# A change to a kernel

A Trainium2 kernel in raw Bass. Each change is traced through the code before it is run; then its result is given, and at the end why.

## The inputs

From the reference program:

~~~python
D_MODEL = 1024
BATCH = 1
SEQ = 512
DEPTH = 2
N_MIXERS = 2
S5_GROUP = 16
S5_GROUPS = D_MODEL // S5_GROUP
S5_STATE = 64
N_HEADS = 16
HEAD_DIM = D_MODEL // N_HEADS
IDX_HEADS = 8
IDX_DIM = 64
TOPK_MAX = 256
Q_BLOCK = 128
ROPE_THETA = 10000.0
D_FF = ((8 * D_MODEL // 3 + 255) // 256) * 256
N_S5 = (DEPTH + 1) // 2
N_DSA = DEPTH // 2
DSA_PROJ = 3 * D_MODEL + IDX_HEADS * IDX_DIM + IDX_DIM + IDX_HEADS
EPS = 1e-6
DEPTH_2 = 1
HEAD_DIM_2 = 64
MEM_LEN = 256
NORM_EPS = 1e-6
NEG = -1e30
SCALE = HEAD_DIM_2 ** -0.5
A_HEADS = 4
A_CONFIGS = ((128, 1), (512, 4), (2048, 16))
B_HEADS = 4
SB_BLOCK = 128
C_HEADS = 4
C_KV_HEADS = 2
C_WINDOW = 128
D_HEADS = 4
MOBA_BLOCK = 256
MOBA_TOPK = 3
MOBA_QCHUNK = 16
BAND_BLOCK = 128
REL_BUCKETS = 32
REL_MAX_DIST = 2048
A_BIAS_LO = 0
C_BIAS_LO = A_HEADS
D_BIAS_LO = A_HEADS + C_HEADS
REL_HEADS = A_HEADS + C_HEADS + D_HEADS
X_HEADS = 4
X_HEAD_DIM = 64
X_W = X_HEADS * X_HEAD_DIM
X_SCALE = X_HEAD_DIM ** -0.5
def setup_inputs(seed=0):
    out = dict(first_inputs(seed))
    for name, value in second_inputs(seed + 1).items():
        if name != "x":
            out[name + "_2"] = value
    return out
def setup_inputs(seed=0):
    import zlib
    import numpy as np
    out = dict(_drawn_inputs(seed))
    spreads = {}
    factors = {'s5_lambda_re': 8.0,
     'dsa_q_norm': 8.0,
     'dsa_k_norm': 8.0,
     'g_mix_2': 3.471,
     'g_group_2': 4.552,
     'sinks_2': 8.0,
     'g_cross_2': 8.0,
     'g_mem_2': 8.0,
     'g_mlp_2': 4.118,
     'g_final_2': 2.745}
    for name, (base, spread) in spreads.items():
        noise = np.random.default_rng([zlib.crc32(name.encode()), seed]).standard_normal(out[name].shape)
        drawn = base * np.exp(spread * noise) if base else spread * noise
        out[name] = jnp.asarray(drawn.astype(out[name].dtype))
    for name, factor in factors.items():
        out[name] = (out[name] * factor).astype(out[name].dtype)
    return out
~~~

## The kernel

This version passes the check below. Parts that the changes do not touch are left out, as marked.

~~~python
from collections import namedtuple
from contextlib import ExitStack
import numpy as np
import concourse.bass as bass
from concourse import mybir
F32 = mybir.dt.float32
F32R = mybir.dt.float32r
I32 = mybir.dt.int32
ALU = mybir.AluOpType
ACT = mybir.ActivationFunctionType
AX = mybir.AxisListType
P = 128
S = 512
# ... lines 14 to 46 left out
Part = namedtuple("Part", "pairs widths ends first last")
def packed(packs):
    units = []
    for p, blocks in enumerate(packs):
        off = 0
        for block in blocks:
            units += [Unit(*u, p, half, off) for half, u in enumerate(block)]
            off += block[0][1].shape[1]
    of = [[t for t, u in enumerate(units) if u.pack == p] for p in range(len(packs))]
    tiles = range(1 + max(u.tile for u in units))
    return units, Part(of, [sum(units[t].k.shape[1] for t in ts if units[t].half == 0) for ts in of], [ts[-1] + 1 for ts in of],
                       [min(u.pack for u in units if u.tile == g) for g in tiles], [max(u.pack for u in units if u.tile == g) for g in tiles])
# ... lines 59 to 66 left out
def shape_constants():
    f = np.float32
    row, col = np.arange(P)[:, None], np.arange(P)[None, :]
    masks = np.stack([np.where(col <= row, 0, -NEG), col >= row, col < row], 1).astype(f)
# ... lines 71 to 115 left out
X_SOFT = 6 * KT
X_XQ = X_SOFT + 6
# ... lines 118 to 154 left out
def program(nc, w, out):
    with ExitStack() as ctx:
        def sem(name):
            return ctx.enter_context(nc.semaphore(name))
# ... lines 159 to 161 left out
        xT_hi = fixed("xT_hi", [P, KT, S], F32R)
# ... lines 163 to 201 left out
        region_at = {n: nc.lookup_mloc(t).addr for n, t in (
            ("arena", arena), ("spare", spare), ("x_hi", xT_hi), ("x_lo", xT_lo), ("w_hi", w_hi), ("w_lo", w_lo), ("raw", raw),
# ... lines 204 to 303 left out
        squares = [place(f"squares{n}", where, at * KB, [P, S]) for n, (where, at) in enumerate((
# ... lines 305 to 334 left out
        turned, x_hi_done, x_lo_done = sem("turned"), sem("x_hi_done"), sem("x_lo_done")
# ... lines 336 to 340 left out
        const_set, ld_rot, ld_masks = sem("const_set"), sem("ld_rot"), sem("ld_masks")
        s5_sq, s5_rstd, s5_u, s5_ut, s5_ut_sb = sem("s5_sq"), sem("s5_rstd"), sem("s5_u"), sem("s5_ut"), sem("s5_ut_sb")
        s5_pw, s5_pw_is, s5_ang, s5_sin = sem("s5_pw"), sem("s5_pw_is"), sem("s5_ang"), sem("s5_sin")
        s5_outa, s5_inw, s5_dec, s5_skip = sem("s5_outa"), sem("s5_inw"), sem("s5_dec"), sem("s5_skip")
        s5_turns, s5_cos, s5_cross, s5_grow, ld_dt, ld_kvv = (
            sem("s5_turns"), sem("s5_cos"), sem("s5_cross"), sem("s5_grow"), sem("ld_dt"), sem("ld_kvv"))
        s5_tab = [sem(f"s5_tab{n}") for n in range(TABS)]
        s5_lag, s5_lag_sb, s5_zero = sem("s5_lag"), sem("s5_lag_sb"), sem("s5_zero")
        s5_taps = [sem("s5_taps0"), sem("s5_taps1")]
        s5_int, s5_int_sb, s5_v, s5_rot, s5_w, s5_cz, s5_x, s5_x_sb, s5_y, s5_gelu = (
            sem("s5_int"), sem("s5_int_sb"), sem("s5_v"), sem("s5_rot"), sem("s5_w"), sem("s5_cz"), sem("s5_x"), sem("s5_x_sb"),
            sem("s5_y"), sem("s5_gelu"))
        x_final = sem("x_final")
        ld_qk, qk_tables = sem("ld_qk"), sem("qk_tables")
        head_sq_done, head_sin, head_added, head_rstd, head_done, q_rstd, key_scaled = (
            sem("head_sq_done"), sem("head_sin"), sem("head_added"), sem("head_rstd"), sem("head_done"), sem("q_rstd"), sem("key_scaled"))
        head_t, head_t_sb, key_cos = sem("head_t"), sem("head_t_sb"), sem("key_cos")
        ki_squared, key_sum = sem("ki_squared"), sem("key_sum")
        ki_sq, ki_rs, ki_done, ki_t, ki_t_sb = sem("ki_sq"), sem("ki_rs"), sem("ki_done"), sem("ki_t"), sem("ki_t_sb")
# ... lines 360 to 366 stand in the diff
        ld_bias, bias_row, bias_row_sb, bias_out, ld_bias_t = (
            sem("ld_bias"), sem("bias_row"), sem("bias_row_sb"), sem("bias_out"), sem("ld_bias_t"))
        grp_sum, grp_row, grp_sq, grp_rstd = sem("grp_sum"), sem("grp_row"), sem("grp_sq"), sem("grp_rstd")
        ld_mem, mem_sq, mem_rstd, ld_last = sem("ld_mem"), sem("mem_sq"), sem("mem_rstd"), sem("ld_last")
        mem_scale, mem_t, mem_t_sb, ld_kvw, kv_done, kv_sb, kv_out, ld_kv = (
            sem("mem_scale"), sem("mem_t"), sem("mem_t_sb"), sem("ld_kvw"), sem("kv_done"), sem("kv_sb"), sem("kv_out"), sem("ld_kv"))
        xq_sb = sem("xq_sb")
        block = ctx.enter_context(nc.Block())
        def f32(ap):
            return ap.bitcast(F32)
        def dsa_block(hp, b):
            mask = masks[:, 0, :] if b == 0 else chosen[:, BLK[b]:BLK[b] + P * (b + 1)]
            return [(qT[:, hp, P * b:P * b + P], kT[:, hp, 0:P * (b + 1)], mask, [v_dsa[:, k, HD * h:HD * h + HD] for k in range(b + 1)],
                     q_ss[:, b, h:h + 1], P * b, None, hp) for h in (2 * hp, 2 * hp + 1)]
        dsa_units, DSA_PART = packed(pack_order([[dsa_block(hp, b) for b in range(TB)] for hp in range(NH // 2)], True))
        def dsa_columns(x, g):
            return x[:, g, :], PS[:, 6 + g % 2, :]
        HYBRID = {"a": (0, 2, 0, v_ab, 0), "b": (4, 6, None, v_ab, 256), "c": (8, 10, 4, v_cd, 0), "d": (12, 14, 8, v_cd, 128)}
        def hybrid_block(group, hp, b):
            q_at, k_at, rel, v, v_at = HYBRID[group]
            first = max(0, b - 1) if group == "c" else 0
            block = []
            for i in range(2):
                h = KV_ORDER[2 * hp + i] if group == "c" else 2 * hp + i
                k_tile = 0 if group == "c" else hp
                v_cols = v_at + HD * (i if group == "c" else h)
                block.append((hqk[:, q_at + hp, P * b:P * b + P], hqk[:, k_at + k_tile, P * first:P * (b + 1)],
                              None if rel is None else bias[:, rel + h, 0:P * (b + 1 - first)][:, ::-1],
                              [v[:, k, v_cols:v_cols + HD] for k in range(first, b + 1)], -1.0, P * b, h if group == "c" else None,
                              2 * "acdb".index(group) + hp))
            return block
        def hybrid_blocks(group):
            return [[hybrid_block(group, hp, b) for b in range(TB)] for hp in range(2)]
        soft_units, SOFT_PART = packed(pack_order(hybrid_blocks("a")) + [[x[b], x[b + 2]] for x in hybrid_blocks("c") for b in range(2)]
# ... lines 401 to 406 stand in the diff
            return gains[:, 8 * KT + k:8 * KT + k + 1]
        def mem_block(hp, b):
            return [(qxT[:, hp, P * b:P * b + P], kxT[:, hp, :], None, [vx[:, m, HD * h:HD * h + HD] for m in range(2)], None, P * b, None, hp)
                    for h in (2 * hp, 2 * hp + 1)]
        mem_units, MEM_PART = packed([[mem_block(hp, b), mem_block(hp, b + 1)] for hp in range(2) for b in (0, 2)])
        def mem_columns(x, g):
            return x[:, g, :], PS[:, 6 + g, :]
        DSA_UNIT, SOFT_UNIT, MEM_UNIT = 0, 64, 112
        PARTS = {DSA_UNIT: DSA_PART, SOFT_UNIT: SOFT_PART, MEM_UNIT: MEM_PART}
        PACK_AT = {DSA_UNIT: 0, SOFT_UNIT: len(DSA_PART.pairs), MEM_UNIT: len(DSA_PART.pairs) + len(SOFT_PART.pairs)}
        def dots_of(u0, u):
            bank = 2 * ((u.pack + (u0 == MEM_UNIT)) % 2) + u.half
            return PS[:, bank, u.off:u.off + u.k.shape[1]]
        def probs_of(u, ring):
            return probs[:, (2 * u.pack + u.half) % ring, u.off:u.off + u.k.shape[1]]
        def turns_until(j0):
            return j0 - (KT if j0 > 3 * KT else 0) - (6 if j0 > X_SOFT else 0) - (2 if j0 > X_MEM else 0)
        HOUT_STEPS = [(j, s, tb, i) for j in range(2) for s in range(2) for i in range(2) for tb in range(TB)]
        HOUT_GROUPS, HOUT_BANKS = ((0, 2), (1, 3)), (0, 1, 2, 3, 4, 6, 7, 5)
# ... lines 426 to 432 left out
        def head_slot(name):
            return DSA_SLOT + 3 + 2 * HEADS.index(name)
        def head_panel(name):
            return DSA_PANEL + 2 + HEADS.index(name)
# ... lines 437 to 439 left out
        def _(sp):
# ... lines 441 to 478 left out
            for j in range(4):
                for k in range(0, KT, 4):
# ... lines 481 to 483 left out
                    if g == 0:
# ... lines 485 to 491 left out
                        for b in range(NB):
# ... lines 493 to 497 left out
                            elif b >= 2:
# ... lines 499 to 614 left out
        def _(pool):
            steps = [0]
            def link(ins):
                ins.then_inc(p_step, 1)
                steps[0] += 1
                pool.wait_ge(p_step, steps[0])
# ... lines 621 to 649 left out
            def split_run(g0, n):
                for g in range(g0, g0 + n):
                    if g < SLOTS:
# ... lines 653 to 657 left out
                        pool.tensor_tensor(w_lo[:, g % 2, cols], raw[:, r % 2, cols], f32(w_hi[:, g % 2, cols]), ALU.subtract).then_inc(w_split, 1)
            def dn_split(cc, i):
                for half in range(DN_HALF):
                    hi, lo = dn_w(cc, i, half)
                    pool.wait_ge(dn_hi, 14 * cc + 2 * i + half + 1)
                    pool.tensor_tensor(lo, dn_raw_of(cc, dn_part(cc, half), *DN_QUARTER[dn_order(cc)[i]]), f32(hi),
                                       ALU.subtract).then_inc(dn_lo_pool, 1)
# ... lines 665 to 744 left out
            for name in HEADS[:5]:
                g, panel = head_slot(name), head_panel(name)
                if name == "v0":
                    query_rstd(0)
                    query_rstd(1)
                split_run(g + 2, 1)
                for tb in range(TB):
                    if tb == 2 and name != "k1":
                        split_run(g + 3, 1)
                    if name[0] == "q":
                        head_add(TB * (1 + int(name[1])) + tb)
                    if name[0] == "k":
                        n = TB * int(name[1]) + tb
                        if name == "k0":
                            head_add(3 * TB + n)
                        key_rstd(n, panel, tb)
                    if name == "v0" and tb >= 2:
                        query_rstd(tb)
# ... lines 763 to 770 stand in the diff
                            c = slice(e % STATS - 1, e % STATS + 1)
                            pool.wait_ge(col_prob, u0 + e + 1)
                            link(pool.tensor_tensor(row_sum[:, c], row_sum[:, c], sink_e[:, c], ALU.add))
                            pool.tensor_tensor(inv_sum[:, c], row_sum[:, c], minus_one[:, 0:1].broadcast_to([P, 2]), ALU.pow).then_inc(col_inv, 2)
                        continue
                    pool.wait_ge(col_prob, u0 + e + 1)
                    pool.tensor_tensor(inv_sum[:, c], row_sum[:, c], minus_one[:, 0:1], ALU.pow).then_inc(col_inv, 1)
            split_run(WO_SLOT, 1)
            invert_columns(dsa_units, DSA_UNIT)
            split_run(WO_SLOT + 1, 3)
            norm_rstd(2)
            split_run(WO_SLOT + 5, 1)
            ffn_split(1)
            split_run(HIN_SLOT + 2, HOUT_SLOT - HIN_SLOT - 1)
            invert_columns(soft_units, SOFT_UNIT)
            split_run(HOUT_SLOT + 1, 1)
            pool.wait_ge(grp_sq, 1)
            rsqrt(rstd[:, 16:32], ssq[:, 16:32], 16, 1.0 / 256).then_inc(grp_rstd, 1)
            split_run(HOUT_SLOT + 2, 3)
# ... lines 790 to 798 left out
        def _(act):
# ... lines 800 to 806 left out
            def link(ins):
                ins.then_inc(a_step, 1)
                steps[0] += 1
                act.wait_ge(a_step, steps[0])
# ... lines 811 to 925 left out
            def turn_hi(j0, n, gain=None, width=S, dst=xT_hi, view=None, banks=4, k0=0, order=range(KT), at=0):
                for n_th in range(k0, n):
                    k = order[n_th]
                    act.wait_ge(turned, turns_until(j0) + n_th + 1)
                    o, i = dst[:, k, 0:width], PS[:, (k + at) % banks, 0:width]
                    if view:
                        o, i = view(dst, k), turned_rows_of(PS, k)
                    act.activation(o, i, ACT.Copy, scale=1.0 if gain is None else gains[:, gain * KT + k:gain * KT + k + 1]).then_inc(x_hi_done, 1)
# ... lines 934 to 957 left out
            def half_hi(j0, gain, banks, i):
                act.wait_ge(turned, turns_until(j0) + i + 1)
                for q in range(2):
                    k, half = 2 * (i % 4) + q, slice(256 * (i // 4), 256 * (i // 4) + 256)
                    ins = act.activation(xT_hi[:, k, half], PS[:, banks[i], 256 * q:256 * q + 256], ACT.Copy,
                                         scale=gains[:, gain * KT + k:gain * KT + k + 1])
                ins.then_inc(x_hi_done, 1)
# ... lines 965 to 978 left out
            turn_hi(0, 2, view=chunk_view)
            gelu(NB - 2)
            states_out(NB - 1)
            turn_hi(0, 4, view=chunk_view, k0=2)
            gelu(NB - 1)
            turn_hi(0, 6, view=chunk_view, k0=4)
            round_run(1, 1)
            turn_hi(0, KT, view=chunk_view, k0=6)
# ... lines 987 to 1048 left out
            def last_odd(cc, h):
                hi, e = hs_of(cc)[0][:, DN_PAIRS[cc] - 1, :, :], DN_TAILS.index(cc)
# ... lines 1051 to 1065 left out
            def ffn_act(layer):
                g0, t0, c0 = FFN_SLOT[layer], FFN_TILE[layer], FFN_CHUNK[layer]
                last = c0 + FFN_DN - 1
                for j in range(FT):
# ... lines 1070 to 1084 left out
                    elif j % 2:
# ... lines 1086 to 1123 left out
            def head_square(name, tb):
                n = TB * ("q0", "q1", "k0", "k1").index(name) + tb
# ... lines 1126 to 1209 left out
            def sink_exponents(units, u0, pack):
                ts = PARTS[u0].pairs[pack]
                act.wait_ge(col_max, u0 + ts[-1] + 1)
                for t in ts[0:2]:
                    c = slice(t % STATS, t % STATS + 3, 2)
                    act.activation(sink_e[:, c], neg_max[:, c], ACT.Exp, bias=sinks[:, units[t].sink:units[t].sink + 1])
            def exponent(units, u0, t, ring):
                c = slice(t % STATS, t % STATS + 1)
                p = probs_of(units[t], ring)
                act.wait_ge(col_max, u0 + (PARTS[u0].ends[units[t].pack] if units[t].mask is None else t + 1))
                if units[t].mask is None:
                    act.activation(p, dots_of(u0, units[t]), ACT.Exp, bias=neg_max[:, c], accum_out=row_sum[:, c]).then_inc(col_prob, 1)
                else:
                    act.activation(p, p, ACT.Exp, bias=neg_max[:, c], scale=-1.0, accum_out=row_sum[:, c]).then_inc(col_prob, 1)
            def columns_act(units, u0, columns, ring=8, gained=False, ahead=0):
                part, at = PARTS[u0], PACK_AT[u0]
                n = len(part.pairs)
                def turned_copy(p):
                    cols, s = part.widths[p], 2 * (p % 2)
                    act.wait_ge(col_turn, 2 * (at + p) + 2)
                    if p >= 2:
                        act.wait_ge(col_pv, at + p - 1)
                    act.activation(probs_t[:, s:s + 2, 0:cols], PS[:, 4:6, 0:cols], ACT.Copy).then_inc(col_turn_sb, 1)
# ... lines 1233 to 1239 stand in the diff
                        act.activation(o, i, ACT.Copy).then_inc(x_hi_done, 1)
                for p in range(n + 4):
                    if p >= n and p - 4 in part.last:
                        columns_hi(part.last.index(p - 4))
                    if 0 <= p - 2 < n:
                        turned_copy(p - 2)
                    if ahead <= p < n:
                        if units[part.pairs[p][0]].sink is not None:
                            sink_exponents(units, u0, p)
                        for t in part.pairs[p]:
                            exponent(units, u0, t, ring)
                    if p < n and p - 4 in part.last:
                        columns_hi(part.last.index(p - 4))
            values_out("v1", 0, 2)
            exponent(dsa_units, DSA_UNIT, 0, 8)
            exponent(dsa_units, DSA_UNIT, 1, 8)
            values_out("v1", 2, 3)
            exponent(dsa_units, DSA_UNIT, 2, 8)
            exponent(dsa_units, DSA_UNIT, 3, 8)
# ... lines 1259 to 1305 left out
            def stick_after(h):
# ... lines 1307 to 1311 left out
                elif 0 <= (h - 3) // 2 < NB:
# ... lines 1313 to 1330 left out
            for name, (h, _) in WOVEN.items():
# ... lines 1332 to 1337 left out
                elif name == "ck":
# ... lines 1339 to 1358 left out
            for t in range(4):
                exponent(soft_units, SOFT_UNIT, t, 6)
            panel_out(VCD_PANEL, VCD_SLOT + 1, v_cd, 384)
            columns_act(soft_units, SOFT_UNIT, soft_columns, 6, True, 1)
# ... lines 1363 to 1424 left out
        def _(dve):
            steps = [0]
            def link(ins):
                ins.then_inc(v_step, 1)
                steps[0] += 1
                dve.wait_ge(v_step, steps[0])
            def pt(i):
                return small[:, i, :]
            tt, ts, stt = dve.tensor_tensor, dve.tensor_scalar, dve.scalar_tensor_tensor
# ... lines 1434 to 1437 left out
            def exp_small(dst, x, a, b, c):
                link(ts(a, x, 88.0, -87.0, ALU.min, ALU.max))
                link(ts(b.bitcast(I32), a, 1.4426950408889634, None, ALU.mult))
                link(dve.tensor_copy(c, b.bitcast(I32)))
                link(stt(a, c, -0.693359375, a, ALU.mult, ALU.add))
                link(stt(a, c, 2.12194440e-4, a, ALU.mult, ALU.add))
                link(ts(b.bitcast(I32), c, 127.0, 8388608.0, ALU.add, ALU.mult))
                link(ts(c, a, 1.0 / 5040, None, ALU.mult))
                for f in (720, 120, 24, 6, 2, 1):
                    link(stt(c, c, 1.0 / f, a, ALU.add, ALU.mult))
                link(stt(dst, c, 1.0, b, ALU.add, ALU.mult))
# ... lines 1449 to 1455 left out
            link(ts(pt(5).bitcast(I32), pt(9), 0.15915494309189535, None, ALU.mult))
            link(dve.tensor_copy(pt(6), pt(5).bitcast(I32)))
            link(stt(pt(9), pt(6), -6.28125, pt(9), ALU.mult, ALU.add))
            link(stt(pt(9), pt(6), -1.9353071795864769e-3, pt(9), ALU.mult, ALU.add))
            ts(pt(11), pt(9), 3.1415925, -3.1415925, ALU.min, ALU.max).then_inc(s5_ang, 1)
            cycles = CH / (2 * np.pi)
            dve.wait_ge(s5_ang, 1)
            link(ts(pt(10), pt(11), cycles, None, ALU.mult))
            ts(pt(0).bitcast(I32), pt(11), cycles, None, ALU.mult)
            dve.wait_ge(s5_sin, 2)
            link(tt(pt(14), pt(13), pt(13), ALU.mult))
            link(ts(pt(14), pt(14), -2.0, 1.0, ALU.mult, ALU.add))
# ... lines 1468 to 1471 left out
            link(ts(pt(5), pw_r[:, :, 1], -1.0, None, ALU.add))
# ... lines 1473 to 1478 left out
            link(tt(pt(16), pt(16), pt(17), ALU.subtract))
            link(tt(pt(16), pt(16), pt(4), ALU.mult))
            link(ts(pt(15), pt(15), sign[:, 0:1], None, ALU.mult))
# ... lines 1482 to 1486 left out
            link(tt(b_n[:, :, :], bar[:, 0, :, :], bar[:, 1, :, :], ALU.subtract))
# ... lines 1488 to 1491 left out
            def powers(lo, n, e):
# ... lines 1493 to 1495 left out
                link(tt(pw_r[:, :, lo + e:lo + e + n], p[:, 0, :, :], p[:, 1, :, :], ALU.subtract))
# ... lines 1497 to 1501 left out
            for side in range(2):
                rows, gs = slice(GP * side, GP * side + GP), slice(G // 2 * side, G // 2 * side + G // 2)
                link(stt(small[rows, 13, 0:G // 2], small[rows, 0, gs].bitcast(I32), -1.0, small[rows, 10, gs], ALU.mult, ALU.add))
            def chunk_turns():
# ... lines 1506 to 1508 left out
                link(ts(turns_i[:, :, :], turns[:, :, :], 1.0, None, ALU.mult))
                tt(turns[:, :, :], turns[:, :, :], turns_i[:, :, :], ALU.subtract).then_inc(s5_turns, 1)
# ... lines 1511 to 1567 left out
                tt(seed[:, :, 1:NC], z[:, :, 0:NC - 1], tab_c[:, gs, 0:NC - 1], ALU.mult)
                tt(sz[:, :, 1:NC], z[:, :, 0:NC - 1], tab_s[:, gs, 0:NC - 1], ALU.mult).then_inc(s5_cz, 1)
            dve.wait_ge(s5_pw, 1)
            chunk_turns()
            input_map(0)
            dve.wait_ge(ld_c, 16 * 2)
            output_map(0)
            input_map(1)
            dve.wait_ge(kv_done, 2)
            link(dve.memset(sz[:, :, 0:1], 0.0))
            for b in range(NB):
                rotate_in(b)
                if b == 0:
                    output_map(1)
                if b + 2 < NB:
                    input_map(b + 2)
                scan_chunks(b)
                if b + 2 < NB:
                    output_map(b + 2)
# ... lines 1587 to 1593 stand in the diff
                        tt(o, i, h, ALU.subtract).then_inc(x_lo_done, 1)
                    else:
                        s = 1.0 if gain is None else gains[:, gain * KT + k:gain * KT + k + 1]
                        stt(o, i, s, h, ALU.mult, ALU.subtract).then_inc(x_lo_done, 1)
            dve.wait_ge(kv_out, 16)
            dve.wait_ge(s5_y, NB - 1)
            turn_lo(0, KT, view=chunk_view)
            def norm_row(n, tb):
                dve.wait_ge(row_rstd, TB * n + tb + 1)
                if n == 6:
                    dve.wait_ge(ld_last, 16)
                    stt(x_out[:, tb, :], x_res[:, tb, :], rstd[:, tb:tb + 1], g_last[:, :], ALU.mult, ALU.mult).then_inc(x_final, 1)
                    return
                ts(x_n[:, tb, 0:512], x_res[:, tb, 0:512], rstd[:, tb:tb + 1], None, ALU.mult).then_inc(norm_left, 1)
            def norm_after(n, tb):
                if tb >= 1:
                    norm_row(n, tb - 1)
# ... lines 1611 to 1617 stand in the diff
                              f32(xT_hi[:, k, half]), ALU.mult, ALU.subtract)
                ins.then_inc(x_lo_done, 1)
            def first_split(g):
                r = raw_of(g)
                dve.wait_ge(w_rounded, r + 1)
                dve.wait_ge(w_split, r)
                tt(w_lo[:, g % 2, :], raw[:, r % 2, :], f32(w_hi[:, g % 2, :]), ALU.subtract).then_inc(w_split, 1)
            def norm_halves(n, add, j0, gain, banks):
                first_split(FIRST_SLOTS[n])
                add(0)
                add(1)
                norm_row(n, 0)
                add(2)
                norm_row(n, 1)
                norm_row(n, 2)
                half_lo(j0, gain, banks, 0)
                add(3)
                for i in range(1, 4):
                    half_lo(j0, gain, banks, i)
# ... lines 1637 to 1663 left out
            def pair_sums(cc, m, h):
# ... lines 1665 to 1669 left out
                tt(h_sum[:, 2, :], h[:, 0, 0:256], h[:, 0, 256:512], ALU.subtract)
                dve.wait_ge(v_step, steps[0])
                link(tt(h_sum[:, 1, :], h_sum[:, 0, :], h[:, 0, 0:256], ALU.subtract))
                tt(h_sum[:, 3, :], h[:, 1, 0:256], h_sum[:, 1, :], ALU.subtract).then_inc(hs_sum, 1)
            def pair_rest(cc, m, h):
                (hi, lo), kk = hs_of(cc), pair_of(cc, m)
                dve.wait_ge(hs_rounded, 2 * kk + 1)
                tt(lo[:, m, 0:2, :], h[:, :, 0:256], f32(hi[:, m, 0:2, :]), ALU.subtract)
                tt(lo[:, m, 2, :], h[:, 1, 256:512], f32(hi[:, m, 2, :]), ALU.subtract)
                dve.wait_ge(hs_rounded, 2 * kk + 2)
                dve.wait_ge(hs_sum, kk + 1)
                tt(lo[:, m, 3:DN, :], h_sum[:, :, :], f32(hi[:, m, 3:DN, :]), ALU.subtract).then_inc(hs_done, 1)
            def dn_first_sum(cc):
# ... lines 1683 to 1687 left out
                tt(sum_a[:, ms, :], dn_raw_of(cc, ms, 0, 1), dn_raw_of(cc, ms, 0, 0), ALU.subtract).then_inc(dn_sum, 1)
            def dn_rest_half(cc, i, half):
# ... lines 1690 to 1692 left out
                tt(lo, dn_sum_of(cc, DN_SUM[p])[:, ms, :], f32(hi), ALU.subtract).then_inc(dn_lo_dve, 1)
# ... lines 1694 to 1711 left out
            def dn_dve(cc):
                dve.wait_ge(dn_sum, 4 * cc + 1)
                dve.wait_ge(hs_done, pair_of(cc, DN_WHOLE[cc]))
                tt(sum_b[:, :, :], dn_raw[:, :, 1, 1, :], sum_a[:, :, :], ALU.subtract).then_inc(dn_sum, 1)
# ... lines 1716 to 1719 left out
                tt(sum_a[:, :, :], dn_raw[:, :, 1, 1, :], dn_raw[:, :, 0, 1, :], ALU.subtract).then_inc(dn_sum, 1)
                dn_add(cc, 1)
                dve.wait_ge(dn_lo_dve, 8 * cc + 4)
                tt(sum_b[:, :, :], dn_raw[:, :, 1, 0, :], sum_b[:, :, :], ALU.subtract).then_inc(dn_sum, 1)
# ... lines 1724 to 1731 left out
            def tail_raw(cc, i):
                dve.wait_ge(dn_lo_pool, 6 * cc + 2 * dn_raws(cc).index(i))
                for half in range(DN_HALF):
                    hi, lo = dn_w(cc, i, half)
                    dve.wait_ge(dn_hi, 14 * cc + 2 * i + half + 1)
                    tt(lo, dn_raw_of(cc, dn_part(cc, half), *DN_QUARTER[dn_order(cc)[i]]), f32(hi), ALU.subtract).then_inc(dn_lo_pool, 1)
            def tail_sum(cc, n):
                ms = slice(0, DN_PAIRS[cc])
                o = dn_sum_of(cc, n)[:, ms, :]
                if n == 1:
                    dve.wait_ge(dn_sum, 4 * cc + 1)
                    ins = tt(o, dn_raw_of(cc, ms, 1, 1), sum_a[:, ms, :], ALU.subtract)
                elif n == 2:
                    ins = tt(o, dn_raw_of(cc, ms, 1, 1), dn_raw_of(cc, ms, 0, 1), ALU.subtract)
                else:
                    dve.wait_ge(dn_sum, 4 * cc + 2)
                    dve.wait_ge(dn_lo_dve, 8 * cc + 2)
                    ins = tt(o, dn_raw_of(cc, ms, 1, 0), dn_sum_of(cc, 1)[:, ms, :], ALU.subtract)
                ins.then_inc(dn_sum, 1)
            def last_even(cc, h):
                m, (hi, lo) = DN_PAIRS[cc] - 1, hs_of(cc)
                dve.wait_ge(hs_last_hi, 4 * DN_TAILS.index(cc) + 1)
                tt(lo[:, m, 0, :], h[:, 0, 0:256], f32(hi[:, m, 0, :]), ALU.subtract).then_inc(hs_last_lo, 1)
            def last_odd(cc, h):
                e, m, (hi, lo) = DN_TAILS.index(cc), DN_PAIRS[cc] - 1, hs_of(cc)
                dve.wait_ge(hs_rounded, 2 * pair_of(cc, m))
                link(tt(h_sum[:, 0, :], h[:, 0, 256:512], h[:, 1, 256:512], ALU.add))
                tt(h_sum[:, 1, :], h_sum[:, 0, :], h[:, 0, 0:256], ALU.subtract).then_inc(hs_last_sum, 1)
# ... lines 1760 to 1762 left out
                tt(lo[:, m, 3:5, :], h_sum[:, 0:2, :], f32(hi[:, m, 3:5, :]), ALU.subtract).then_inc(hs_last_lo, 1)
                dn_rest_half(cc, 1, 1)
                tt(h_sum[:, 2, :], h[:, 0, 0:256], h[:, 0, 256:512], ALU.subtract)
                tt(h_sum[:, 3, :], h[:, 1, 0:256], h_sum[:, 1, :], ALU.subtract).then_inc(hs_last_sum, 1)
# ... lines 1767 to 1770 left out
                tt(lo[:, m, 5:DN, :], h_sum[:, 2:4, :], f32(hi[:, m, 5:DN, :]), ALU.subtract)
                tt(lo[:, m, 1:3, :], h[:, 1, :].rearrange("p (c n) -> p c n", n=256), f32(hi[:, m, 1:3, :]),
                   ALU.subtract).then_inc(hs_last_lo, 1)
# ... lines 1774 to 1784 left out
            def ffn_dve(layer):
                g0, t0, c0 = FFN_SLOT[layer], FFN_TILE[layer], FFN_CHUNK[layer]
                last = c0 + FFN_DN - 1
                for j in range(FT):
# ... lines 1789 to 1803 left out
                    elif j % 2:
# ... lines 1805 to 1829 left out
            for j, (dst, scale) in enumerate(((rope_q, -HD ** -0.5), (rope_k, 1.0))):
# ... lines 1831 to 1836 left out
                if scale != 1.0:
                    link(ts(dst[:, :, :, :], dst[:, :, :, :], scale, None, ALU.mult))
            ts(sinks_neg[:, :], sinks[:, :], -1.0, None, ALU.mult).then_inc(qk_tables, 1)
# ... lines 1840 to 1871 left out
            def head(name, tb):
                n = TB * ("q0", "q1", "k0", "k1").index(name) + tb
# ... lines 1874 to 1889 left out
            ts(w_idx[:, :, :], ki_raw[:, :, HD:HD + NI], NI ** -0.5, None, ALU.mult)
# ... lines 1891 to 1899 left out
            def index_score(e):
# ... lines 1901 to 1904 left out
                if h == 0:
                    if e:
                        dve.wait_ge(idx_sum, e)
                    ts(sc[:, 0:n - P], PS[:, e % 4, 0:n - P], w_idx[:, b, h:h + 1], None, ALU.mult)
                    stt(sc[:, n - P:n], PS[:, e % 4, n - P:n], w_idx[:, b, h:h + 1], masks[:, 0, :], ALU.mult, ALU.subtract).then_inc(idx_sum, 1)
                else:
                    dve.wait_ge(idx_sum, e)
                    stt(sc, PS[:, e % 4, 0:n], w_idx[:, b, h:h + 1], sc, ALU.mult, ALU.add).then_inc(idx_sum, 1)
# ... lines 1913 to 1920 left out
            def choose(b):
# ... lines 1922 to 1929 left out
                link(ts(rk, sc, least, BIG, ALU.is_le, ALU.mult))
                link(dve.tensor_reduce(above[:, :], rk, AX.X, ALU.add, negate=True))
                link(ts(eq[:, 0:n], sc, least, BIG, ALU.is_equal, ALU.mult))
                link(dve.tensor_tensor_scan(sn[:, 0:n], one[:, 0:1].broadcast_to([P, n]), eq[:, 0:n], above[:, 0:1], ALU.mult, ALU.add))
                link(stt(sn[:, 0:n], sn[:, 0:n], (TOPK - n) * BIG, eq[:, 0:n], ALU.is_le, ALU.mult))
                tt(chosen[:, cols], rk, sn[:, 0:n], ALU.subtract).then_inc(idx_chosen, 1)
            def columns_row_max(units, u0, t, ring=8):
                u = units[t]
                mask, scale, sink = u.mask, u.scale, u.sink
                p, s, m = probs_of(u, ring), dots_of(u0, u), neg_max[:, t % STATS:t % STATS + 1]
                dve.wait_ge(col_dot, u0 + PARTS[u0].ends[u.pack] - 1 + u.half)
                if 2 * u.pack >= ring:
                    dve.wait_ge(col_turn, 2 * (PACK_AT[u0] + u.pack) + u.half - ring + 1)
                if mask is None:
                    dve.tensor_reduce(m, s, AX.X, ALU.max, negate=True).then_inc(col_max, 1)
                else:
                    if u0 == DSA_UNIT:
                        dve.wait_ge(q_rstd, TB)
                    dve.tensor_tensor_reduce(p, s, mask, scale, -3 * NEG if sink is None else sinks_neg[:, sink:sink + 1],
                                             ALU.add, ALU.min, m).then_inc(col_max, 1)
            def columns_dve(units, u0, j0, columns, first=0, ring=8, gained=False, during=None):
                part = PARTS[u0]
                n = len(part.pairs)
                def normalise(t):
                    p = probs_of(units[t], ring)
                    dve.wait_ge(col_inv, u0 + t + 1)
# ... lines 1956 to 1962 stand in the diff
                        tt(o, i, h, ALU.subtract).then_inc(x_lo_done, 1)
                for p in range(first):
                    for t in part.pairs[p]:
                        normalise(t)
                for p in range(n + 5):
                    if first <= p < n:
                        for t in part.pairs[p]:
                            columns_row_max(units, u0, t, ring)
                    if first <= p - 1 < n:
                        for t in part.pairs[p - 1]:
                            normalise(t)
                    if p - 5 in part.last:
                        columns_lo(part.last.index(p - 5))
                    if during is not None:
                        during(p)
            for i in range(4):
                index_score(i)
            for tb in range(TB):
                head("q0", tb)
# ... lines 1982 to 2025 left out
            def stick_rows(p):
# ... lines 2027 to 2033 left out
                tt(squares[k][:, :], o, o, ALU.mult).then_inc(stick_sq, 1)
                link(ts(xT_hi[:, k, :], o, group_gain(k), None, ALU.mult))
                stt(xT_lo[:, k, :], o, group_gain(k), f32(xT_hi[:, k, :]), ALU.mult, ALU.subtract).then_inc(stick_x, 1)
            dve.wait_ge(ld_bias_t, 16)
            columns_dve(soft_units, SOFT_UNIT, X_SOFT, soft_columns, 0, 6, True, stick_rows)
            dve.wait_ge(grp_rstd, 1)
            for c, (j, s, tb, i) in enumerate(HOUT_STEPS):
# ... lines 2041 to 2043 left out
                else:
                    dve.wait_ge(ho_ready, 7 * slot + TB * i + tb + 1)
                if c >= TB:
                    dve.wait_ge(ho_free, hout_freed(c - TB))
                xs, r = x_res[:, tb, 512 * j:512 * j + 512], 16 + 4 * tb + HOUT_GROUPS[s][i]
                ins = stt(xs, PS[:, HOUT_BANKS[c % 8], :], rstd[:, r:r + 1], xs, ALU.mult, ALU.add)
# ... lines 2050 to 2053 left out
                else:
                    ins.then_inc(ho_free, 1)
# ... lines 2056 to 2069 left out
            for j in range(MLP_UP):
                h = mlp_hid[j % 2]
                c, at = divmod(j, MLP_RUN)
                if j == MLP_UP - 1:
# ... lines 2074 to 2083 left out
                    break
# ... lines 2085 to 2090 left out
                elif at == MLP_RUN - 1:
# ... lines 2092 to 2110 left out
            ts(x_out[:, 3, 0:512], x_out[:, 3, 0:512], rstd[:, 3:4], None, ALU.mult).then_inc(x_final, 1)
        @block.tensor
        def _(pe):
# ... lines 2114 to 2235 left out
            def s5_turn(i):
                pe.wait_ge(s5_gelu, i + 5)
                if i >= 2:
                    pe.wait_ge(x_lo_done, 2 * i - 2)
# ... lines 2240 to 2278 left out
            def n_slot(g, par, ni, ks, hi, lo, first, last, n=512, tbs=TB, inc=1, turns=None, after=None, past=0):
                pe.wait_ge(w_split, raw_of(g) + 1)
                for tb in range(tbs):
                    if turns is not None:
                        pe.wait_ge(x_lo_done, turns[tb])
# ... lines 2284 to 2292 left out
                    elif last:
# ... lines 2294 to 2296 left out
            def t_slot(g, par, ti, pair, hi, lo, width=S, step=(2 * P, P), turns=None, after=None):
# ... lines 2298 to 2313 left out
                if after is not None:
                    for k in range(KT):
                        pe.wait_ge(x_lo_done, turns - KT + k + 1)
# ... lines 2317 to 2321 left out
                for k in range(KT):
                    pe.wait_ge(x_lo_done, turns - KT + k + 1)
# ... lines 2324 to 2328 left out
            def half_turn(n, tb, banks, j0, freed=None):
# ... lines 2330 to 2333 left out
                for i in range(4):
                    if tb == 2 and banks[4 + i] in banks[0:4]:
                        pe.wait_ge(x_lo_done, j0 + banks.index(banks[4 + i]) + 1)
# ... lines 2337 to 2353 left out
            def t_slot_halves(g, par, ti, n, j0, freed):
# ... lines 2355 to 2357 left out
                def tile(t, k, half):
                    cols, width = slice(256 * k + P * t, 256 * k + P * t + P), slice(256 * half, 256 * half + 256)
                    return three(PS[:, t, width], w_hi[:, par, cols], w_lo[:, par, cols],
                                 xT_hi[:, k, width], xT_lo[:, k, width], True, k == 0, k == KT - 1)
                for k in range(KT):
                    if k % 2 == 0:
                        pe.wait_ge(x_lo_done, j0 + k // 2 + 1)
# ... lines 2365 to 2370 left out
                for k in range(KT):
                    if k % 2 == 0:
                        pe.wait_ge(x_lo_done, j0 + 5 + k // 2)
# ... lines 2374 to 2378 left out
            def n_slot_first(g, par, ni, n, j0):
                banks = 2 * PANEL_BANKS
                pe.wait_ge(w_split, raw_of(g) + 1)
                def rows(i, tb):
                    pe.wait_ge(x_lo_done, j0 + 4 * (tb // 2) + i + 1)
                    if i == 0:
                        pe.wait_ge(n_free, ni * TB + tb + 1)
                    for k in (2 * i, 2 * i + 1):
                        cols = slice(512 * k, 512 * k + 512)
                        ins = three(PS[:, 4 + tb, :], w_hi[:, par, cols], w_lo[:, par, cols],
                                    xT_hi[:, k, P * tb:P * tb + P], xT_lo[:, k, P * tb:P * tb + P], False, k == 0, False)
# ... lines 2390 to 2401 left out
            for j in range(4):
                for k in range(2 if j < 3 else 1):
                    g = GLU_SLOT + 2 * j + k
                    n_slot(g, g % 2, GLU_PANEL + j, range(4 * k, 4 * k + 4), xT_hi, xT_lo, k == 0, k == 1,
                           turns=None if j else [4 * k + 4] * TB, after=None if g else last_turn)
            g = GLU_SLOT + 7
            n_slot_halves(g, g % 2, GLU_PANEL + 3, range(4, KT), xT_hi, xT_lo, 0, FIRST_BANKS + LATE_BANKS, KT)
# ... lines 2409 to 2440 left out
            def dn_lo_ready(cc, i, half):
                p = dn_order(cc)[i]
                if p in DN_QUARTER:
                    pe.wait_ge(dn_lo_pool, 6 * cc + 2 * dn_raws(cc).index(i) + half + 1)
                else:
                    pe.wait_ge(dn_lo_dve, 8 * cc + 2 * DN_SUM[p] + half + 1)
            def dn_bank_free(cc, i, t):
                p = dn_order(cc)[i]
                if p in DN_BEHIND:
                    pe.wait_ge(dn_added, 14 * cc + 2 * dn_order(cc).index(DN_BEHIND[p]) + t + 1)
            def dn_pe(cc, tiles_free, panels, products=DN):
# ... lines 2452 to 2455 left out
                for i in range(products):
                    if dn_order(cc)[i] == 2:
                        pe.wait_ge(t_free, tiles_free)
                    if cc in DN_TAILS and i < 4:
                        pe.wait_ge(hs_last_lo, 3 * DN_TAILS.index(cc) + (1, 2, 2, 3)[i])
# ... lines 2461 to 2477 left out
            def ffn_pe(layer, n, j0, freed, panels):
                g0, t0 = FFN_SLOT[layer], FFN_TILE[layer]
                t_slot_halves(g0, g0 % 2, t0, n, j0, freed)
                for j in range(1, FT):
# ... lines 2482 to 2485 left out
                    t_slot(g, g % 2, t0 + j, (t0 + j) % 2, xT_hi, xT_lo)
# ... lines 2487 to 2494 left out
            def panel(g0, ni, n=512, after=None, past=0):
                for k in range(2):
                    n_slot(g0 + k, (g0 + k) % 2, ni, range(4 * k, 4 * k + 4), xT_hi, xT_lo, k == 0, k == 1, n, after=after, past=past)
# ... lines 2498 to 2514 left out
            n_slot(g + 1, (g + 1) % 2, DSA_PANEL, range(4, KT), xT_hi, xT_lo, False, True, turns=[3 * KT] * TB)
            pe.wait_ge(w_split, raw_of(g + 2) + 1)
            for k in range(KT):
# ... lines 2518 to 2520 left out
                ins = three(PS[0:HD + NI, 3, :], w_hi[:, g % 2, cols], w_lo[:, g % 2, cols], xT_hi[:, k, :], xT_lo[:, k, :],
# ... lines 2522 to 2569 left out
            def columns_dot(units, u0, s_read, t):
                u = units[t]
                rows = slice(HD * u.half, HD * u.half + HD)
                if u.pack >= 2:
                    pe.wait_ge(s_read, u0 + PARTS[u0].ends[u.pack - 2])
                mm(dots_of(u0, u), u.q[rows], u.k[rows], start=True, stop=True).then_inc(col_dot, 1)
            def columns_pe(units, u0, j0, s_read, banks=None, ring=8, ahead=0):
                part, at = PARTS[u0], PACK_AT[u0]
                n = len(part.pairs)
                def turn(p):
                    for half in range(2):
                        for t in part.pairs[p][half::2]:
                            u = units[t]
                            pe.wait_ge(col_norm, u0 + t + 1)
# ... lines 2584 to 2587 left out
                def weigh(p):
                    pe.wait_ge(col_turn_sb, at + p + 1)
                    for g in (g for g in range(2, len(part.first)) if part.first[g] == p):
                        pe.wait_ge(x_lo_done, j0 + g - 1)
                    for t in part.pairs[p][0::2]:
                        u = units[t]
                        for j in range(len(u.v)):
                            for i in range(2):
                                ins = mm(PS[HD * i:HD * i + HD, 6 + u.tile % 2, u.at:u.at + P], units[t + i].v[j],
                                         probs_t[:, 2 * (p % 2) + i, u.off + P * j:u.off + P * j + P], start=j == 0, stop=j == len(u.v) - 1)
                    ins.then_inc(col_pv, 1)
                for p in range(n + 3):
                    if ahead <= p < n:
                        for t in part.pairs[p]:
                            columns_dot(units, u0, s_read, t)
# ... lines 2603 to 2620 left out
            n_slot(g, g % 2, WO_PANEL, range(4), xT_hi, xT_lo, True, False, turns=[last - 4, last - 4, last - 1, last])
            n_slot(g + 1, (g + 1) % 2, WO_PANEL, range(4, KT), xT_hi, xT_lo, False, True, turns=[last] * TB)
            g = WO_SLOT + 2
            n_slot(g, g % 2, WO_PANEL + 1, range(4), xT_hi, xT_lo, True, False)
            n_slot_halves(g + 1, (g + 1) % 2, WO_PANEL + 1, range(4, KT), xT_hi, xT_lo, 2, FIRST_BANKS + LATE_BANKS, 4 * KT)
            ffn_pe(1, 2, 4 * KT, (n_free, TB * (WO_PANEL + 3)), WO_PANEL + 2)
            def hin_tile(name, after=None):
                g, ti, _, _ = HIN_TILES[name]
                t_slot(g, g % 2, ti, ti % 2, xT_hi, xT_lo, after=after)
            def hin_single(name, after):
# ... lines 2631 to 2633 left out
                for k in range(KT):
                    cols = slice(P * k, P * k + P)
                    ins = three(PS[:, 2 * (ti % 2), :], w_hi[:, g % 2, cols], w_lo[:, g % 2, cols], xT_hi[:, k, :], xT_lo[:, k, :],
# ... lines 2637 to 2689 left out
            def soft_ahead(place):
                if place == 2:
                    pe.wait_ge(st_out, 2)
                if place in (4, 5):
                    if place == 4:
                        pe.wait_ge(t_free, HIN_TILE + 10)
                    for t in (2 * place - 8, 2 * place - 7):
                        columns_dot(soft_units, SOFT_UNIT, col_max, t)
            panel(VCD_SLOT, VCD_PANEL, 384, after=soft_ahead)
            columns_pe(soft_units, SOFT_UNIT, X_SOFT, col_max, TB * (VCD_PANEL + 2), 6, 1)
            def group_sums():
                pe.wait_ge(soft_sq, 6)
                pe.wait_ge(stick_sq, 2)
                for hp in range(2):
                    for group in range(4):
                        ins = mm(PS[32 * group:32 * group + 32, 5, :], ones[:, 0:32], squares[2 * group + hp][:, :],
# ... lines 2706 to 2712 left out
            for c, (j, s, tb, i) in enumerate(HOUT_STEPS):
# ... lines 2714 to 2717 left out
                if c == 0:
                    pe.wait_ge(x_lo_done, X_SOFT + 4)
                if 5 <= c < 7:
                    pe.wait_ge(x_lo_done, X_SOFT + c)
                if c == 7:
                    pe.wait_ge(grp_sq, 1)
                if (j, s, i, tb) == (0, 1, 0, 0):
                    pe.wait_ge(stick_x, 2)
                if c >= 8:
# ... lines 2727 to 2729 left out
                    else:
                        pe.wait_ge(ho_free, hout_freed(c - 8))
                for hp in range(2):
                    k, cols = 2 * HOUT_GROUPS[s][i] + hp, slice(512 * (2 * i + hp), 512 * (2 * i + hp) + 512)
                    ins = three(PS[:, bank, :], w_hi[:, par, cols], w_lo[:, par, cols], xT_hi[:, k, P * tb:P * tb + P],
                                xT_lo[:, k, P * tb:P * tb + P], False, hp == 0, hp == 1)
                ins.then_inc(w_used if tb == TB - 1 and i == 1 else ho_ready, 1)
# ... lines 2737 to 2747 left out
            t_slot(XQ_SLOT, XQ_SLOT % 2, XQ_TILE, 0, xT_hi, xT_lo, turns=X_XQ + KT, after=mem_ahead)
# ... lines 2749 to 2752 left out
            def xo_part(j, tb, k):
                if k == 0:
                    pe.wait_ge(n_free, TB * (XO_PANEL + j) + tb + 1)
                pe.wait_ge(x_lo_done, X_MEM + 1 + (k if tb < 3 else 1))
                cols = slice(D * k + 512 * j, D * k + 512 * j + 512)
                ins = three(PS[:, 4 + tb, :], w_hi[:, par, cols], w_lo[:, par, cols],
                            xT_hi[:, k, P * tb:P * tb + P], xT_lo[:, k, P * tb:P * tb + P], False, k == 0, k == 1)
# ... lines 2760 to 2768 left out
            for j in range(MLP_UP):
# ... lines 2770 to 2773 left out
                t_slot(g, g % 2, ti, j % 2, xT_hi, xT_lo, turns=None if j else X_MLP + KT)
# ... lines 2775 to 2819 left out
~~~

## The check

Each version is built for the chip and then run in the instruction-level simulator with its race detector on. The run must end, and the outputs must be finite and agree with the reference within bounds. A version can fail by a data race, a semaphore race, a deadlock, NaN or inf, wrong values, a read of memory that it has not written, or a refusal by the build. The simulator fills memory that was never written with NaN and refuses most reads of bytes that still belong to an earlier tile.

## Change 1, to the kernel above

~~~diff
--- before.py
+++ after.py
@@ -360,7 +360,7 @@
         idx_dot, idx_relu, idx_sum, idx_chosen = sem("idx_dot"), sem("idx_relu"), sem("idx_sum"), sem("idx_chosen")
         st_dot, st_sig, st_prob, st_turn, st_turn_sb, st_pv, st_out = (
             sem("st_dot"), sem("st_sig"), sem("st_prob"), sem("st_turn"), sem("st_turn_sb"), sem("st_pv"), sem("st_out"))
-        stick_x, stick_sq, soft_sq, ho_ready, ho_free = sem("stick_x"), sem("stick_sq"), sem("soft_sq"), sem("ho_ready"), sem("ho_free")
+        stick_x, stick_sq, soft_sq, soft_o, ho_ready, ho_free = sem("stick_x"), sem("stick_sq"), sem("soft_sq"), sem("soft_o"), sem("ho_ready"), sem("ho_free")
         col_dot, col_max, col_prob, col_inv, col_norm, col_turn, col_turn_sb, col_pv = (
             sem("col_dot"), sem("col_max"), sem("col_prob"), sem("col_inv"), sem("col_norm"), sem("col_turn"), sem("col_turn_sb"),
             sem("col_pv"))
@@ -401,6 +401,9 @@
                                        + pack_order(hybrid_blocks("d"), True))
         stick_units = [u for x in hybrid_blocks("b") for b in (0, 2, 1, 3) for u in x[b]]
         SOFT_TILES, STICK_TILES = [0, 1, 4, 5, 6, 7], [2, 3]
+        SOFT_COPIED = 4
+        def hi_until(j):
+            return j - (SOFT_COPIED if j > X_SOFT else 0)
         def soft_columns(x, g):
             return x[:, SOFT_TILES[g], :], PS[:, 6 + g % 2, :]
         def group_gain(k):
@@ -763,8 +766,17 @@
                 if name == "k1":
                     pool.wait_ge(key_scaled, 2)
                     split_run(g + 3, 1)
+            def soft_square(g):
+                row = squares[SOFT_TILES[g]][:, :]
+                pool.wait_ge(x_lo_done, X_SOFT + g + 1)
+                pool.tensor_tensor(row, row, row, ALU.mult).then_inc(soft_sq, 1)
             def invert_columns(units, u0):
-                for e in range(len(units)):
+                part = PARTS[u0]
+                for e in range(len(units) + 1):
+                    if u0 == SOFT_UNIT and e in part.ends and part.ends.index(e) - 5 in part.last[:SOFT_COPIED]:
+                        soft_square(part.last.index(part.ends.index(e) - 5))
+                    if e == len(units):
+                        break
                     c = slice(e % STATS, e % STATS + 1)
                     if units[e].sink is not None:
                         if e % 2:
@@ -1233,7 +1245,9 @@
                 def columns_hi(g):
                     o, i = columns(xT_hi, g)
                     act.wait_ge(col_pv, at + part.last[g] + 1)
-                    if gained:
+                    if gained and g < SOFT_COPIED:
+                        act.activation(squares[SOFT_TILES[g]][:, :], i, ACT.Copy).then_inc(soft_o, 1)
+                    elif gained:
                         act.activation(squares[SOFT_TILES[g]][:, :], i, ACT.Square).then_inc(soft_sq, 1)
                         act.activation(o, i, ACT.Copy, scale=group_gain(SOFT_TILES[g])).then_inc(x_hi_done, 1)
                     else:
@@ -1587,7 +1601,7 @@
             def turn_lo(j0, n, gain=None, width=S, hi=xT_hi, lo=xT_lo, view=None, banks=4, order=range(KT), at=0):
                 for n_th in range(n):
                     k = order[n_th]
-                    dve.wait_ge(x_hi_done, j0 + n_th + (2 - n_th % 2 if view else 1))
+                    dve.wait_ge(x_hi_done, hi_until(j0 + n_th + (2 - n_th % 2 if view else 1)))
                     o, h, i = lo[:, k, 0:width], f32(hi[:, k, 0:width]), PS[:, (k + at) % banks, 0:width]
                     if view:
                         o, h, i = view(lo, k), f32(view(hi, k)), turned_rows_of(PS, k)
@@ -1611,7 +1625,7 @@
                 if tb == TB - 1:
                     norm_row(n, tb)
             def half_lo(j0, gain, banks, i):
-                dve.wait_ge(x_hi_done, j0 + i + 1)
+                dve.wait_ge(x_hi_done, hi_until(j0 + i + 1))
                 for q in range(2):
                     k, half = 2 * (i % 4) + q, slice(256 * (i // 4), 256 * (i // 4) + 256)
                     ins = stt(xT_lo[:, k, half], PS[:, banks[i], 256 * q:256 * q + 256], gains[:, gain * KT + k:gain * KT + k + 1],
@@ -1956,7 +1970,13 @@
                     ts(p, p, inv_sum[:, t % STATS:t % STATS + 1], None, ALU.mult).then_inc(col_norm, 1)
                 def columns_lo(g):
                     (o, i), (h, i) = columns(xT_lo, g), columns(f32(xT_hi), g)
-                    dve.wait_ge(x_hi_done, j0 + g + 1)
+                    if gained and g < SOFT_COPIED:
+                        row = squares[SOFT_TILES[g]][:, :]
+                        dve.wait_ge(soft_o, g + 1)
+                        link(ts(columns(xT_hi, g)[0], row, group_gain(SOFT_TILES[g]), None, ALU.mult))
+                        stt(o, row, group_gain(SOFT_TILES[g]), h, ALU.mult, ALU.subtract).then_inc(x_lo_done, 1)
+                        return
+                    dve.wait_ge(x_hi_done, hi_until(j0 + g + 1))
                     if gained:
                         stt(o, i, group_gain(SOFT_TILES[g]), h, ALU.mult, ALU.subtract).then_inc(x_lo_done, 1)
                     else:
~~~

### Trace

1. Hunks in order.
- Semaphore `soft_o` is added.
- `SOFT_COPIED = 4` and `hi_until(j)` are added; the latter subtracts 4 above `X_SOFT` = 48.
- Pool gains `soft_square(g)`, squaring `squares[SOFT_TILES[g]]` in place and raising `soft_sq`. `invert_columns` runs one trip longer to place it.
- ACT `columns_hi`: for g < 4, one Copy of bank 6+g%2 into the squares row with `soft_o`. The Square, the xT_hi write and the `x_hi_done` increment go.
- DVE `turn_lo` and `half_lo` wait through `hi_until`.
- DVE `columns_lo`: for g < 4 it waits `soft_o`, writes xT_hi, then xT_lo, from the row.

2. Operands. The row and `PS[:, 6 + g % 2, :]` are both [128, 512]. Pool's `tensor_tensor` has both inputs and its output in `squares`, which is SBUF: group_sums feeds these rows to a matmul, and the old code placed them in SBUF arenas. The rule that GpSimd cannot access PSUM is kept. On DVE, `ts(columns(xT_hi, g)[0], row, group_gain(...))` has the form that `stick_rows` already uses for its tiles. Are the rows plain fp32, so that the unsquared value loses nothing? The body of `place` is left out; `fixed("xT_hi", ..., F32R)` names its narrower type explicitly, while squares passes no type. No printed line shows rounding in the row.

3. Counts on `x_hi_done`. Before the soft phase it stands at 48. Tiles 0 to 3 no longer raise it; g=4 makes 49 and g=5 makes 50. `columns_lo(4)` waits hi_until(48+4+1) = 49, and `columns_lo(5)` waits 50. The next phase starts at X_XQ = 54, where the first `turn_lo` wait is hi_until(55) = 51, the first increment after 50. The largest argument before the soft phase is 48, which is not above X_SOFT and stays 48. In view mode j0 = 0, far below. The three printed waiters are all converted. Whether a left-out line waits on `x_hi_done` is not visible. `turned` counts PE turns, so `turns_until` needs no correction.

4. Does a DVE write to xT_hi race with an older PE read? ACT waits `col_pv` at + part.last[g] + 1 before its Copy, and DVE waits `soft_o` g+1. PE matmuls finish in program order according to the Trainium skill's TensorE page, so the VCD panel's reads of xT_hi precede that col_pv. The chain reaches the DVE write.

5. Same-engine read after write on DVE: `stt(o, row, ..., h, ...)` reads h that `ts` has just written. The Trainium skill's VectorE page says the DRAIN does not make this safe. `link` puts a v_step increment on `ts` and waits for it before `stt`, closing it. The link counter is local to DVE and `stick_rows` uses it serially.

6. PE readers of the new xT_hi. HOUT's c=0 waits X_SOFT+4 = 52 on `x_lo_done`, raised by the stt after the linked ts. HOUT_GROUPS[0] = (0, 2) reads tiles 0, 1, 4, 5, which are SOFT_TILES[0..3]. Both halves are in place.

7. PSUM banks 6 and 7. `weigh` at the first pack of g ≥ 2 waits x_lo_done j0+g-1, hence columns_lo(g-2). For g=2 that is columns_lo(0), behind soft_o 1, behind ACT's only read of bank 6. The DVE no longer reads the bank for g < 4. At g=4 the wait is for columns_lo(2), likewise after the copy. HOUT steps 5 and 6, on banks 6 and 7, wait 53 and 54, after the unchanged g=4 and 5. No reuse is early.

8. Pool overwrites the row in place. DVE reads it twice: the ts is linked, and the stt raises x_lo_done to 48+g+1. Pool waits exactly that. ACT's write precedes through soft_o. Both the RAW and the WAR are ordered.

9. Is each `soft_square` emitted once? The soft units number 112-64 = 48, hence 24 two-unit blocks, eight per group. Group a has widths 128, 256, 384, 512 for each of two hp: 2560 columns, at least five packs of 512. Group c has four explicit packs (384 and 512 columns). Group d again needs at least five. With five each, n = 14; c occupies packs 5 to 8, so last[2] = 6 and last[3] = 8. The square of g=3 falls at pack 13, whose end is e = 48. The range is now len(units)+1 = 49 and the call stands before the break, so it is reached. Group d's minimum of five packs guarantees last[3]+5 ≤ n-1 in general. The body of `pack_order` is left out, but the block widths fix that minimum. A last pack shared by tiles 0 and 1 would already lose a `columns_hi` in the old loops, so their lasts are distinct and `index` finds each g.

10. Sink units: group c handles two at each odd e and `continue`s. Pack ends are even, as every block has two units. At e = ends[p], both members of every earlier pair have been inverted. The inserted call splits no pair.

11. Could Pool's new wait close a cycle? Take g=3, last 8. Pool has inverted packs 0 to 13 before waiting for x_lo_done 52. DVE raises it in trip 13: row_max of pack 13, normalise of pack 12 (needs inversions already issued), then columns_lo(3). That waits for ACT's columns_hi(3) in trip 12, after exponents of pack 12, whose maxima DVE made in trip 12, and for PE's weigh(8), which needs norms of pack 8. A middle case is g=2, last 6: Pool stops after pack 11, and DVE trip 11 needs only the inversions of pack 10. For g=0, if its last is 2, Pool stops after pack 7 and DVE trip 7 normalises pack 6. Each time Pool is one pack ahead of the need. `stick_rows` runs in those trips; its first lines are left out, and its printed increments do not touch Pool.

12. `soft_sq` now has increments from two engines, four from Pool and two from ACT. The one printed wait asks for 6, the whole total, so no subset can satisfy it. `soft_o` has one incrementer and waits 1 to 4 in order. group_sums therefore sees four Pool squares and two ACT squares complete. Pool issues its last square before `wait_ge(grp_sq, 1)`, so that pair cannot deadlock.

13. Row lifetime. Each squares row of SOFT_TILES is still first written by ACT after the same `col_pv` wait and last read by group_sums after soft_sq 6. No aliased region is occupied earlier or longer than the final reader already required. Values are the same products: o·o, rounded o·gain, and o·gain minus that.

14. Weighing. No fault follows from the printed lines. The riskiest new access is Pool's in-place square of a row that DVE reads twice; `pool.wait_ge(x_lo_done, X_SOFT + g + 1)` closes it. The remaining doubts are the row's type and an unseen x_hi_done waiter. The forecast is that the version will pass.

Verdict before the run: it passes the check (chance of passing: 89 in 100).

### Result

The version passed the check. It also gave the right result on a Trainium2 chip.

## Why change 1 passed

A near version deadlocked:

~~~text
DeadlockException: Deadlock detected!
simulate(): machine quiescent with 13 timeline(s) still parked — deadlock:
  Core 0: PE is stuck at I-15178 (EventSemaphore, just before kernel.py:2723): soft_sq (Sem222) is 5 and must be >= 6. Everything found on this core that adds to it has run; ACT I-3438 (Activation, kernel.py:1249) is the last in program order.
  Core 0: DVE is stuck at I-6683 (EventSemaphore, just before kernel.py:2067): grp_rstd (Sem242) is 0 and must be >= 1. PL I-1388 (TensorTensor, kernel.py:639) would add 1, but comes 1 instruction after I-1386, where PL is stuck.
[cut]
~~~

From that version to this one:

~~~diff
--- before.py
+++ after.py
@@ -773,7 +773,9 @@
             def invert_columns(units, u0):
                 part = PARTS[u0]
-                for e in range(len(units)):
+                for e in range(len(units) + 1):
                     if u0 == SOFT_UNIT and e in part.ends and part.ends.index(e) - 5 in part.last[:SOFT_COPIED]:
                         soft_square(part.last.index(part.ends.index(e) - 5))
+                    if e == len(units):
+                        break
                     c = slice(e % STATS, e % STATS + 1)
                     if units[e].sink is not None:
~~~

The easiest place to break is the Pool trip count. `invert_columns` emits a tile's square when `e` is the end of the pack five after that tile's last pack. With groups a and d at their five-pack minimum, the soft packs number 14 and tile g=3 ends at pack 8. Its square therefore belongs at pack 13, whose end is 48 = `len(units)`.

`range(len(units))` stops at 47. `range(len(units) + 1)` reaches 48, and `if e == len(units): break` stands after the square and before any read of `units[48]`.

The near version differs only in these lines. Its message gives PE stuck because `soft_sq` "is 5 and must be >= 6": three Pool squares plus ACT's two for g=4 and 5. PE's `wait_ge(soft_sq, 6)` in `group_sums` then never ends. Pool is stuck at I-1386, shortly before the instruction that would raise `grp_rstd` (I-1388), likely at `pool.wait_ge(grp_sq, 1)`, and DVE waits on `grp_rstd`.

The deciding rule comes from the code and the message: the increments emitted must reach the awaited count.

The in-place square is ordered after both DVE reads by `pool.wait_ge(x_lo_done, X_SOFT + g + 1)`. The linked `ts` orders the new xT_hi before `stt` reads it, which the Trainium skill's VectorE page requires of a same-engine read.

The trace in hindsight. The forecast was right. Step 9 decided it: 48 units, a square for g=3 at pack 13, and a range extended to reach e = 48. Step 12 supplies the total of four Pool and two ACT increments, which the near run's count of 5 confirms from the other side. Step 9 took the fourteen packs from a five-pack minimum, since `pack_order` is left out; the near run's single missing increment agrees with it. Steps 2 and 3 left the row's type and unseen `x_hi_done` waiters open; the check and the chip run settle both as far as the result goes.

To carry over. When work moves to another engine's loop and is keyed to pack ends, check that the loop reaches the final end value, here `len(units)`, and count the emitted increments against the wait's total.
